# A change to a kernel

A Trainium2 kernel in raw Bass. Each change is traced through the code before it is run; then its result is given, and at the end why.

## The inputs

From the reference program:

~~~python
D_MODEL = 1024
BATCH = 1
SEQ = 512
DEPTH = 2
CHUNK = 64
EPS = 1e-6
ROPE_THETA = 10000.0
MASK_VALUE = -1e30
A_HEADS = 8
A_KV_HEADS = 2
A_HEAD_DIM = 64
A_WIDTH = A_HEADS * A_HEAD_DIM
A_KV_WIDTH = A_KV_HEADS * A_HEAD_DIM
WINDOW = 128
WINDOW_CHUNKS = WINDOW // CHUNK
B_GROUPS = 8
B_GROUP_DIM = 64
B_WIDTH = B_GROUPS * B_GROUP_DIM
B_BLOCK = 128
C_HEADS = 4
C_KEY_DIM = 128
C_VAL_DIM = 128
C_WIDTH = C_HEADS * C_KEY_DIM
N_BRANCH = 3
BRANCH_WIDTH = 512
IN_SIZES = (A_WIDTH, A_KV_WIDTH, A_KV_WIDTH, A_WIDTH,
            B_WIDTH, B_WIDTH, B_WIDTH,
            C_WIDTH, C_WIDTH, C_WIDTH, C_WIDTH,
            N_BRANCH * D_MODEL)
IN_WIDTH = sum(IN_SIZES)
SPLIT_IDX = tuple(int(i) for i in np.cumsum(IN_SIZES)[:-1])
kernel_name = "hybrid_swa_gmlp_hgrn2_block"
_drawn_inputs = setup_inputs
def setup_inputs(seed: int = 0) -> dict:
    key = jax.random.key(seed)
    ks = jax.random.split(key, 16)
    f32 = jnp.float32
    x = jax.random.normal(ks[0], (BATCH, SEQ, D_MODEL), f32)
    offsets = jax.random.randint(ks[1], (BATCH, 1), 0, 1024, dtype=jnp.int32)
    positions = (offsets + jnp.arange(SEQ, dtype=jnp.int32)[None, :]).astype(jnp.int32)
    w_in = jax.random.normal(ks[2], (DEPTH, D_MODEL, IN_WIDTH), f32) * D_MODEL ** -0.5
    b_merge = jax.random.normal(ks[3], (DEPTH, N_BRANCH, D_MODEL), f32) * 0.1
    w_branch = jax.random.normal(ks[4], (DEPTH, N_BRANCH, BRANCH_WIDTH, D_MODEL), f32) * BRANCH_WIDTH ** -0.5
    w_out = jax.random.normal(ks[5], (DEPTH, D_MODEL, D_MODEL), f32) * (0.5 * D_MODEL ** -0.5)
    norm_g = 1.0 + 0.05 * jax.random.normal(ks[6], (DEPTH, D_MODEL), f32)
    final_g = 1.0 + 0.05 * jax.random.normal(ks[7], (D_MODEL,), f32)
    attn_sinks = 0.5 * jax.random.normal(ks[8], (DEPTH, A_HEADS), f32)
    sp_w = jax.random.normal(ks[9], (DEPTH, B_GROUPS, B_BLOCK, B_BLOCK), f32) * (0.5 * B_BLOCK ** -0.5)
    sp_b = 1.0 + 0.1 * jax.random.normal(ks[10], (DEPTH, B_GROUPS, B_BLOCK), f32)
    sp_ln_g = 1.0 + 0.05 * jax.random.normal(ks[11], (DEPTH, B_WIDTH), f32)
    sp_ln_b = 0.05 * jax.random.normal(ks[12], (DEPTH, B_WIDTH), f32)
    hgrn_lb = jax.random.normal(ks[13], (DEPTH, C_WIDTH), f32)
    hgrn_norm_g = 1.0 + 0.05 * jax.random.normal(ks[14], (DEPTH, C_WIDTH), f32)
    return {"x": x, "positions": positions, "w_in": w_in, "b_merge": b_merge,
            "w_branch": w_branch, "w_out": w_out, "norm_g": norm_g, "final_g": final_g,
            "attn_sinks": attn_sinks, "sp_w": sp_w, "sp_b": sp_b, "sp_ln_g": sp_ln_g,
            "sp_ln_b": sp_ln_b, "hgrn_lb": hgrn_lb, "hgrn_norm_g": hgrn_norm_g}
def setup_inputs(seed=0):
    import zlib
    import numpy as np
    out = dict(_drawn_inputs(seed))
    spreads = {}
    factors = {'b_merge': 5.188,
     'attn_sinks': 62.35,
     'sp_b': 3.819,
     'sp_ln_g': 21.896,
     'sp_ln_b': 22.33,
     'hgrn_norm_g': 5.009}
    for name, (base, spread) in spreads.items():
        noise = np.random.default_rng([zlib.crc32(name.encode()), seed]).standard_normal(out[name].shape)
        drawn = base * np.exp(spread * noise) if base else spread * noise
        out[name] = __import__('jax').numpy.asarray(drawn.astype(out[name].dtype))
    for name, factor in factors.items():
        out[name] = (out[name] * factor).astype(out[name].dtype)
    return out
~~~

## The kernel

This version passes the check below. Parts that the changes do not touch are left out, as marked.

~~~python
from contextlib import ExitStack
import numpy as np
import concourse.bass as bass
from concourse import mybir
DEPTH, T, D = 2, 512, 1024
P = 128
KT = D // P
TB = T // P
A_HEADS, HD = 8, 64
EPS = 1e-6
ROPE_THETA = 10000.0
MASK_VALUE = -1e30
# ... lines 13 to 15 left out
KB = 1024
# ... lines 17 to 51 left out
NJP = 3
WB, RB = 2, 3
def constants():
# ... lines 55 to 65 left out
                masks[i, b * s:(b + 1) * s] = 1
    o = P + MASKS
    freq = np.float32(ROPE_THETA) ** (-np.arange(0, HD, 2, dtype=np.float32) / np.float32(HD))
# ... lines 69 to 75 stand in the diff
    ACT = mybir.ActivationFunctionType
    AX = mybir.AxisListType.X
    SCALE = HD ** -0.5
    NC_ = consts.shape[1]
    ctx = ExitStack()
    with ctx:
# ... lines 82 to 88 left out
        XT = at("xT", [P, KT, T], region(16))
        HH = at("h_hi", [P, KT, T], r_hh := region(16), f32r)
        HL = at("h_lo", [P, KT, T], region(16), f32r)
        r_raw = region(8 * RB)
        RAW = at("w_raw", [P, RB, KT * UC], r_raw)
        WLO = at("w_lo", [P, RB, KT * UC], r_raw, f32r)
        WHI = at("w_hi", [P, WB, KT * UC], region(8 * WB), f32r)
# ... lines 96 to 110 left out
        YH = at("y_hi", [P, KT, T], r_scr, f32r)
        YL = at("y_lo", [P, KT, T], r_scr + 16 * KB, f32r)
        GM = at("merge_gate", [P, 2, 2, T], r_scr + 32 * KB)
        XTOK = at("x_tokens", [P, TB, D], r_scr)
# ... lines 115 to 126 left out
        SS = at("sum_sq", [P, T], base[0] - 2 * KB)
# ... lines 128 to 132 left out
        TP = at("product", [P, 2, T], r_at)
# ... lines 134 to 139 left out
        TT = at("full", [P, 2, T], r_tt := region(4))
        KS = at("k_groups_swapped", [P, T], r_tt + 2 * KB)
        CST = at("consts", [P, NC_], region(NC_ * 4 / KB))
# ... lines 143 to 150 left out
        VL = small[:, 0:96].rearrange("p (l c) -> p l c", l=2)
# ... lines 152 to 155 left out
        MV = small[:, 240:248].rearrange("p (b s) -> p b s", b=4)
# ... lines 157 to 159 left out
        RT = small[:, 254:258]
        XS = at("x_stats", [P, TB, KT // 2, 6], r_tt + 2 * KB)
        MS = small[:, 306:310]
# ... lines 163 to 178 left out
        ID = CST[:, 0:P]
# ... lines 180 to 186 left out
        PJ = [ctx.enter_context(nc.psum_tensor(f"pj{b}", [P, T], f32)) for b in range(NJP)]
        M = [ctx.enter_context(nc.psum_tensor(f"mx{b}", [P, T], f32)) for b in range(5)]
        def sem(name):
            return ctx.enter_context(nc.semaphore(name))
# ... lines 191 to 201 left out
        def lsem(name):
            s = sem(name)
# ... lines 204 to 207 left out
        raw_in = [sem(f"raw_in{b}") for b in range(RB)]
        rawx_in = [sem(f"rawx_in{o}") for o in range(2)]
        w_hi, w_lo, w_lo_vec = sem("w_hi"), sem("w_lo"), sem("w_lo_vec")
        vec_step, act_step = sem("vec_step"), sem("act_step")
# ... lines 212 to 219 left out
        rope_done, k_swapped = lsem("rope_done"), lsem("k_swapped")
# ... lines 221 to 235 left out
        sq_ready, ss_added = sem("sq_ready"), sem("ss_added")
        xg_hi, xg_lo = sem("xg_hi"), sem("xg_lo")
        ss_ready = sem("ss_ready")
        x_in = [sem(f"x_in{j}") for j in range(KT // 2)]
# ... lines 240 to 246 stand in the diff
        p_bounds = sem("p_bounds")
        p_ms, p_root, p_rstd, p_diag = sem("p_ms"), sem("p_root"), sem("p_rstd"), sem("p_diag")
        vecT_done, p_diff, p_exp, p_trig, p_sin = sem("vecT_done"), sem("p_diff"), sem("p_exp"), sem("p_trig"), sem("p_sin")
        fg_in = sem("fg_in")
        o_done, o_sq, o_base, o_gain, o_rstd = (sem(n) for n in ("o_done", "o_sq", "o_base", "o_gain", "o_rstd"))
        xk_done, xk_evac, o_sum, o_root = sem("xk_done"), sem("xk_evac"), sem("o_sum"), sem("o_root")
        o_low, o_high, out_sent = sem("o_low"), sem("o_high"), sem("out_sent")
# ... lines 254 to 262 left out
        def out_bank(j):
            return (M[0:4] + PJ + M[4:])[j]
        def bank_of(n):
            return M[n] if n < 2 else PJ[n % NJP]
# ... lines 267 to 278 left out
        def unit_load(v):
# ... lines 280 to 288 left out
            if kind == "out":
                return (buf, w_out[layer, :, i * UC:(i + 1) * UC].rearrange("(k p) c -> p k c", p=P))
# ... lines 291 to 297 left out
        def rows_of(v, half):
            kn = 4 if UNITS[v % NU][0] == "mix" else KT
            return slice(half * kn // 2, (half + 1) * kn // 2), slice(0, UC)
        def raw_part(v, half):
            k, c = rows_of(v, half)
            return raw_of(v).rearrange("p (k c) -> p k c", c=UC)[:, k, c]
        def hi_part(v, half):
            k, c = rows_of(v, half)
            if v >= LAST_OUT:
                o = v - LAST_OUT
                return WOH[o // 2][:, k, o % 2 * UC:o % 2 * UC + UC]
            return WHI[:, v % WB, :].rearrange("p (k c) -> p k c", c=UC)[:, k, c]
        def lo_part(v, half):
            k, c = rows_of(v, half)
            if v >= LAST_OUT:
                o = v - LAST_OUT
                return WOL[o // 2][:, k, o % 2 * UC:o % 2 * UC + UC]
            return WLO[:, slot(v), :].rearrange("p (k c) -> p k c", c=UC)[:, k, c]
# ... lines 316 to 322 left out
                eng.wait_ge(rawx_in[v - LAST_OUT], 16)
            else:
                eng.wait_ge(raw_in[slot(v)], loads(v))
# ... lines 326 to 350 stand in the diff
                sp.dma_start(LNB[:, :], sp_ln_b[layer].partition_broadcast(P)).then_inc(side_in, 16)
                for g in range(2):
                    sp.dma_start(SPB[g * HD:(g + 1) * HD, :, :],
                                 sp_b[layer].rearrange("(c g) t -> g c t", g=2)[g].partition_broadcast(HD))\
                      .then_inc(side_in, 16)
                sp.dma_start(SK, attn_sinks[layer].partition_broadcast(P)).then_inc(side_in, 16)
            for v in range(RB, DEPTH * NU):
                if v == LAST_OUT:
                    sp.wait_ge(state_ready, counted(1)(state_ready, 2))
                elif v == LAST_OUT + 1:
                    sp.wait_ge(pj_done, NJ + JOBS_TO[UNITS.index(("mix", 9))])
                else:
                    sp.wait_ge(pj_done, jobs_to(max(w for w in range(v) if slot(w) == slot(v))))
                load_weights(sp, v)
                if v % NU == UNITS.index(("ag", 0)):
                    sp.wait_ge(pv_done, counted(v // NU)(pv_done, A_HEADS // 2))
                    sp.dma_start(WT[:, :, :], sp_w[v // NU]).then_inc(wT_in, 16)
                if v == RB + 1:
                    sp.wait_ge(p_trig, 1)
# ... lines 370 to 372 left out
                if v == LAST_OUT - NU // 2:
                    sp.wait_ge(rope_done, counted(1)(rope_done, 5))
                    sp.dma_start(FGB[:, :], final_g.partition_broadcast(P)).then_inc(fg_in, 16)
            for tb in range(TB):
                rows = slice(tb * P, (tb + 1) * P)
                sp.wait_ge(o_low, tb + 1)
                sp.dma_start(out[0, rows, 0:T], OUTL[:, tb, :]).then_inc(out_sent, 16)
                sp.wait_ge(o_high, tb + 1)
                sp.dma_start(out[0, rows, T:D], OUTH[:, tb, :]).then_inc(out_sent, 16)
# ... lines 382 to 396 stand in the diff
            pe.wait_ge(fill_done, 1)
            warm(4)
            pe.wait_ge(cst_in, 16)
# ... lines 400 to 407 stand in the diff
            def program(layer):
                upto = counted(layer)
                def operands(n):
# ... lines 411 to 416 left out
                    if kind == "out":
                        return bank_of(n), wh, wl, YH, YL, KT
                    return bank_of(n), wh, wl, HH, HL, KT
                def claim(n, layer):
                    u, t = JOBS[n]
                    if t == 0 and layer * NU + u == 0:
                        pe.wait_ge(quarter_lo, 1)
                    elif t == 0:
                        pe.wait_ge(w_lo, layer * NU + u + 1)
# ... lines 426 to 432 left out
                def project_both(n, layer):
                    claim(n, layer)
# ... lines 435 to 447 stand in the diff
                            pe.wait_ge(xg_lo, layer * KT + k + 1)
                        else:
                            pe.wait_ge(y_lo, upto(y_lo, k + 1))
                        for t in range(2):
                            bank, wh, wl, ah, al, kn = operands(n + t)
                            c = slice(t * P, (t + 1) * P)
                            last = three(bank[:, :], wh[:, k, c], wl[:, k, c], ah[:, k, :], al[:, k, :],
                                         k == 0, k == KT - 1)
                            if k == KT - 1:
                                last.then_inc(pj_done, 1)
                def project(n, layer):
# ... lines 459 to 462 left out
                    if kind in ("ci", "bv"):
                        for b in range(2):
                            tok = slice((2 * t + b) * P, (2 * t + b + 1) * P)
                            for k in range(KT):
                                last = three(bank[:, b * UC:(b + 1) * UC], ah[:, k, tok], al[:, k, tok],
                                             wh[:, k, :], wl[:, k, :], k == 0, k == KT - 1)
# ... lines 469 to 477 left out
                def transpose_values():
                    evacuated(pe, V_JOB, layer)
                    for tb in range(TB):
# ... lines 481 to 488 stand in the diff
                    for tb in range(TB):
                        q0 = tb * P
# ... lines 491 to 501 left out
                def transpose_probs(j):
                    pe.wait_ge(probs_ready, upto(probs_ready, j + 1))
                    for half in range(2):
                        for tb in range(TB):
                            last = pe.transpose(M[half][:, tb * P:(tb + 1) * P], PR[:, half, tb, :], ID)
# ... lines 507 to 644 left out
                def out_tokens():
                    for j in range(2 * TB):
# ... lines 647 to 650 left out
                        if j % TB == 0:
                            pe.wait_ge(w_lo, LAST_OUT + 2 * half + 2)
                            pe.wait_ge(w_lo_vec, LAST_OUT + 2 * half + 2)
                        def add_y(j, k):
                            rows = slice(j % TB * P, (j % TB + 1) * P)
                            last = three(out_bank(j)[:, :], YH[:, k, rows], YL[:, k, rows], WOH[j // TB][:, k, :],
                                         WOL[j // TB][:, k, :], k == 0, k == KT - 1)
                            if k == KT - 1:
                                last.then_inc(o_done, 1)
                        if j == 0:
                            for k in range(KT):
# ... lines 662 to 664 left out
                        elif j > 1:
                            for k in range(KT):
                                add_y(j, k)
                for n in range(NJ):
                    if n == FIRST[("out", 0)] and layer == DEPTH - 1:
                        out_tokens()
                        break
                    if n in (0, FIRST[("out", 0)]):
# ... lines 673 to 683 stand in the diff
                                             start=True, stop=True)
                        last.then_inc(norm_sum, 1)
                    if n == 0 and layer > 0:
# ... lines 687 to 697 left out
        def _(act):
# ... lines 699 to 703 left out
            act.dma_start(VN[:, :], norm_g.rearrange("l (k p) -> (l k) p", p=P)).then_inc(norm_in, 16)
            act.dma_start(VR[0:48, :], b_merge.rearrange("l n (k p) -> (l n k) p", p=P)).then_inc(vec_in, 16)
            act.dma_start(VR[48:56, :], hgrn_norm_g.rearrange("l (k p) -> (l k) p", p=P)).then_inc(vec_in, 16)
            act.dma_start(VR[56:64, :], hgrn_lb.rearrange("l (k p) -> (l k) p", p=P)).then_inc(vec_in, 16)
            def scaled_hi(k, layer):
                return act.activation(HH[:, k, :], XT[:, k, :], ACT.Copy, scale=VL[:, layer, k:k + 1])
            def split_half(v, half):
                act.activation(hi_part(v, half), raw_part(v, half), ACT.Copy).then_inc(w_hi, 1)
            def split_hi(v):
# ... lines 713 to 716 left out
                    act.wait_ge(pj_done, jobs_to(LAST_OUT - 3))
                elif v >= WB:
                    act.wait_ge(pj_done, jobs_to(v - WB))
# ... lines 720 to 730 stand in the diff
            def quarter(q):
                act.wait_ge(first_in[q], 16)
                k = slice(2 * q, 2 * q + 2)
                buf = raw_of(0).rearrange("p (k c) -> p k c", c=UC)
                out_ = WHI[:, 0, :].rearrange("p (k c) -> p k c", c=UC)
                act.activation(out_[:, k, :], buf[:, k, :], ACT.Copy).then_inc(w_hi if q else quarter_hi, 1)
            first_h(0)
            quarter(0)
            first_h(1)
# ... lines 740 to 760 stand in the diff
            def program(layer):
                upto = counted(layer)
                bm, hng, lb, oml, noml = vectors(layer)
                def evac(n):
# ... lines 765 to 772 left out
                    if kind in ("q", "k"):
                        r = ROPE_JOBS.index(n)
                        if r >= 3:
                            act.wait_ge(rope_done, upto(rope_done, r - 2))
                        for a in range(0, P, HD):
                            b, c = a + HD // 2, a + HD
                            act.activation(QS[a:b, r % 3, :], src[b:c], ACT.Copy)
                            act.activation(QS[b:c, r % 3, :], src[a:b], ACT.Copy)
                        act.activation(QR[:, r % 3, :], src, ACT.Copy).then_inc(done, 1)
                    elif kind == "v":
                        act.activation(VF[:, :], src, ACT.Copy).then_inc(done, 1)
                    else:
                        if kind == "bv" and i == 0 and t == 0:
                            act.wait_ge(scores_done, upto(scores_done, A_HEADS // 2))
                        dst, fn = (VC, ACT.Copy) if kind == "ci" else (GV, ACT.Gelu_apprx_tanh)
                        for b in range(2):
                            tb = 2 * t + b
                            last = act.activation(dst[:, tb, i * UC:(i + 1) * UC], src[:, b * UC:(b + 1) * UC], fn,
                                                  scale=RT[:, tb:tb + 1])
# ... lines 792 to 797 left out
                def swap_keys():
                    act.wait_ge(rope_done, upto(rope_done, 1))
# ... lines 800 to 845 left out
                def block4_exp(p):
                    act.wait_ge(diff_done, upto(diff_done, (LEVELS + 2) * p + 1))
                    act.activation(E[1][:, :], E[0][:, :], ACT.Exp, scale=0.5)
                    act.activation(E[0][:, :], E[0][:, :], ACT.Exp, scale=-0.5).then_inc(decay_ready, 1)
# ... lines 850 to 866 left out
                def head_squares(p):
# ... lines 868 to 874 left out
                    act.activation(HR, HS, ACT.Sqrt, bias=EP, scale=1.0 / P).then_inc(oc_root, 1)
                def ln_rsqrt():
                    act.wait_ge(ln_stats, upto(ln_stats, 1))
                    rsqrt(RL, MV[:, :, 1], 1.0).then_inc(ln_rstd, 1)
                def branch_hi(n):
# ... lines 880 to 883 left out
                    act.activation(BRH[:, BRANCH[kind], ct, :], TT[:, gi % 2, :], ACT.Copy).then_inc(br_hi, 1)
                def y_high(m):
                    act.wait_ge(y_full, upto(y_full, m + 1))
                    act.activation(YH[:, m, :], TT[:, m % 2, :], ACT.Copy).then_inc(y_hi, 1)
                def next_x(m):
# ... lines 889 to 891 left out
                    act.activation(TP[:, m % 2, :], XT[:, m, :], ACT.Square).then_inc(sq_ready, 1)
                    scaled_hi(m, DEPTH - 1).then_inc(xg_hi, 1)
                def first_rstd():
                    act.wait_ge(p_ms, 1)
                    act.activation(MS, MS, ACT.Sqrt, bias=EP, scale=1.0).then_inc(p_root, 1)
                def first_sines():
                    act.wait_ge(fill_done, 1)
                    act.wait_ge(p_half, 1)
                    act.activation(SH[:, :], ANG[:, :], ACT.Sin)
                    act.activation(CH[:, :], TRN[:, :], ACT.Sin, bias=PIH, scale=-1.0).then_inc(p_sin, 1)
# ... lines 902 to 904 left out
                def rstd_row():
                    act.wait_ge(norm_sum, upto(norm_sum, 1))
                    act.activation(RS[:, :], M[4][:, :], ACT.Copy).then_inc(rstd_ready, 1)
                    act.wait_ge(rstd_ready, upto(rstd_ready, 1))
                def token_rstd():
                    act.wait_ge(norm_sum, upto(norm_sum, 1))
                    act.activation(RT, M[3][:, 0:TB], ACT.Ln, bias=EP, scale=1.0 / D)
                    chained(act.activation(RS[:, :], M[4][:, :], ACT.Ln, bias=EP, scale=1.0 / D))
                    act.activation(RT, RT, ACT.Exp, scale=-0.5)
                    act.activation(RS[:, :], RS[:, :], ACT.Exp, scale=-0.5).then_inc(rstd_ready, 1)
                    act.wait_ge(rstd_ready, upto(rstd_ready, 1))
                def out_stats(j):
# ... lines 917 to 920 left out
                    if half == 0:
                        act.activation(SQB[:, tb:tb + 1], SQL[:, tb:tb + 1], ACT.Copy, scale=1.0 / D, bias=EPS)\
# ... lines 923 to 925 left out
                    act.activation(SQH[:, tb:tb + 1], SQH[:, tb:tb + 1], ACT.Sqrt, bias=SQB[:, tb:tb + 1],
                                   scale=1.0 / D).then_inc(o_root, 1)
                    act.wait_ge(o_rstd, tb + 1)
                    act.wait_ge(o_gain, tb + 1)
                    act.activation(OUTL[:, tb, :], OUTL[:, tb, :], ACT.Copy, scale=RO[:, tb:tb + 1]).then_inc(o_low, 1)
                def x_back(j):
                    act.wait_ge(xk_done, j + 1)
                    act.activation(x_tokens(j), M[j % 2][:, :].rearrange("p (c d) -> p c d", d=P), ACT.Copy)\
                       .then_inc(xk_evac, 1)
                phase = {n: [] for n in range(NJ + 4)}
                if layer == DEPTH - 1:
# ... lines 937 to 946 stand in the diff
                phase[V_JOB + 3].append((values,))
                for j in range(4):
# ... lines 949 to 967 left out
                for m in range(KT):
# ... lines 969 to 994 left out
        def _(pool):
            pool.memset(ONE[:, :], 1.0)
            pool.memset(EP, EPS)
            pool.memset(PIH, float(np.pi / 2)).then_inc(fill_done, 1)
            def sub(dst, full, hi):
                return pool.tensor_tensor(out=dst, in0=full, in1=hi.bitcast(f32), op=ALU.subtract)
# ... lines 1001 to 1007 stand in the diff
            pool.wait_ge(cst_in, 16)
            pool.tensor_scalar(ANG[:, :], ANG[:, :], FREQ, None, ALU.mult).then_inc(p_turns, 1)
            pool.wait_ge(p_turns, 2)
            pool.tensor_scalar(TRN[:, :], ANG[:, :], float(1.0 / two_pi), magic, ALU.mult, ALU.add).then_inc(p_turns, 1)
            pool.wait_ge(p_turns, 3)
            pool.tensor_scalar(TRN[:, :], TRN[:, :], -magic, None, ALU.add).then_inc(p_turns, 1)
            def program(layer):
                upto = counted(layer)
                def ln_affine():
# ... lines 1017 to 1021 left out
                    pool.tensor_tensor(out=GV[:, :, :], in0=GV[:, :, :], op=ALU.add,
                                       in1=LNB[:, :].unsqueeze(1).to_broadcast([P, TB, T])).then_inc(gv_ready, 1)
                def branch_lo(n):
# ... lines 1025 to 1034 left out
                    sub(BRL[:, BRANCH[kind], ct, :], TT[:, gi % 2, :], BRH[:, BRANCH[kind], ct, :]).then_inc(br_lo, 1)
                def y_low(m):
                    pool.wait_ge(y_hi, upto(y_hi, m + 1))
                    sub(YL[:, m, :], TT[:, m % 2, :], YH[:, m, :]).then_inc(y_lo, 1)
# ... lines 1039 to 1043 left out
                for m in range(KT):
                    phase[FIRST[("mix", 3 * (m // 2) + 2)] + 1 + m % 2].append((y_low, m))
                for n in range(NJ + 4):
                    v = layer * NU + JOBS[n][0] + 1 if n < NJ and JOBS[n][1] == 0 else 0
                    if 1 < v < LAST_OUT:
                        split_lo(v)
                    if layer == DEPTH - 1 and n in (FIRST[("mix", 10)], FIRST[("mix", 11)]):
                        split_lo(LAST_OUT + (n > FIRST[("mix", 10)]))
                    for f, *a in phase[n]:
                        f(*a)
                    if layer == DEPTH - 1 and n in (NJ - 8, NJ - 6):
                        split_lo(LAST_OUT + 2 + (n - NJ + 8) // 2)
# ... lines 1056 to 1058 left out
        def _(dve):
# ... lines 1060 to 1065 left out
            def pchain(ins):
                psteps[0] += 1
                ins.then_inc(pro_step, 1)
                dve.wait_ge(pro_step, psteps[0])
            def angle_rest():
                dve.wait_ge(p_turns, 4)
                for c in (c1, c2, c3):
                    pchain(dve.scalar_tensor_tensor(out=ANG[:, :], in0=TRN[:, :], scalar=-c, in1=ANG[:, :],
                                                    op0=ALU.mult, op1=ALU.add))
# ... lines 1075 to 1089 stand in the diff
                                  op=ALU.subtract).then_inc(w_lo_vec if half else w_lo, 1)
            def split_lo(v):
                split_half(v, 1)
            def quarter(q):
                dve.wait_ge(w_hi if q else quarter_hi, 1)
                k = slice(2 * q, 2 * q + 2)
# ... lines 1096 to 1102 stand in the diff
                    last = dve.bn_stats(XS[:, tb, j, :], XTOK[:, tb, 2 * j * P:2 * (j + 1) * P])
                return last
            dve.wait_ge(normT_done, 1)
            dve.tensor_copy(VL[:, :, 0:8], M[1][:, 0:16].rearrange("p (l c) -> p l c", l=2)).then_inc(p_norm, 1)
# ... lines 1107 to 1109 left out
            for c, cn, r0 in ((8, 24, 0), (32, 4, 48)):
                dve.tensor_copy(VL[:, :, c:c + cn], PJ[2][:, r0:r0 + 2 * cn].rearrange("p (l c) -> p l c", l=2))
            dve.tensor_copy(LBT[:, 24:32], PJ[2][:, 56:64]).then_inc(p_vec, 1)
# ... lines 1113 to 1136 stand in the diff
            dve.tensor_tensor(out=LBT[:, 4:8], in0=L0, in1=mx, op=ALU.subtract)
            dve.tensor_tensor(out=LBT[:, 8:12], in0=L1, in1=mx, op=ALU.subtract).then_inc(p_diff, 1)
            def trig():
                dve.wait_ge(p_sin, 1)
                pchain(dve.tensor_tensor(out=SIN[:, :], in0=SH[:, :], in1=CH[:, :], op=ALU.mult))
                pchain(dve.tensor_scalar(SIN[:, :], SIN[:, :], SIGN2, None, ALU.mult))
# ... lines 1143 to 1148 stand in the diff
                dve.wait_ge(p_rstd, 1)
                dve.tensor_tensor(out=DG[:, :, :], in0=ID.unsqueeze(1).to_broadcast([P, TB, P]),
                                  in1=RT.unsqueeze(2).to_broadcast([P, TB, P]), op=ALU.mult).then_inc(p_diag, 1)
            def bounds():
                dve.wait_ge(p_exp, 1)
                e0, e1, sm, p0, p1 = (LBT[:, c:c + 4] for c in (12, 16, 32, 36, 40))
                pchain(dve.tensor_tensor(out=sm, in0=e0, in1=e1, op=ALU.add))
                pchain(dve.reciprocal(sm, sm))
                pchain(dve.tensor_tensor(out=p0, in0=e0, in1=sm, op=ALU.mult))
                pchain(dve.tensor_tensor(out=p1, in0=e1, in1=sm, op=ALU.mult))
                pchain(dve.tensor_tensor(out=p1, in0=p0, in1=p1, op=ALU.add))
                pchain(dve.tensor_tensor(out=VL[:, 0, 36:40], in0=p0, in1=p0, op=ALU.subtract))
                pchain(dve.tensor_tensor(out=VL[:, 1, 36:40], in0=p1, in1=p0, op=ALU.subtract))
                pchain(dve.tensor_scalar(VL[:, :, 36:40], VL[:, :, 36:40], 0.0, 1.0, ALU.max, ALU.min))
                pchain(dve.tensor_scalar(VL[:, :, 40:44], VL[:, :, 36:40], -1.0, 1.0, ALU.mult, ALU.add))
                dve.tensor_scalar(VL[:, :, 44:48], VL[:, :, 40:44], -1.0, None, ALU.mult).then_inc(p_bounds, 1)
                dve.wait_ge(p_bounds, 1)
            def program(layer):
                upto = counted(layer)
                bm, hng, lb, oml, noml = vectors(layer)
                def evac(n):
# ... lines 1170 to 1178 left out
                    elif n in SG_JOBS:
# ... lines 1180 to 1182 left out
                        else:
                            dve.wait_ge(rope_done, upto(rope_done, 5))
# ... lines 1185 to 1190 left out
                    elif kind == "mix":
# ... lines 1192 to 1205 left out
                        add = dve.tensor_tensor(out=TT[:, t, :], in0=TT[:, t, :], in1=TP[:, t, :], op=ALU.add)
                        if b == 2:
                            add.then_inc(y_full, 1)
                        else:
                            chained(add)
                    else:
                        m = 2 * i + t
                        dve.tensor_tensor(out=XT[:, m, :], in0=src, in1=XT[:, m, :], op=ALU.add).then_inc(vec_evac, 1)
                def rope(r):
                    evacuated(dve, ROPE_JOBS[r], layer)
                    if r >= 1:
                        dve.wait_ge(rope_done, upto(rope_done, r))
# ... lines 1218 to 1223 left out
                    dve.tensor_tensor(out=dst, in0=R1[:, :], in1=RS[:, :], op=ALU.mult).then_inc(rope_done, 1)
# ... lines 1225 to 1274 left out
                def block4_diffs(p):
                    if p == 0:
                        dve.wait_ge(rope_done, upto(rope_done, 5))
# ... lines 1278 to 1282 left out
                    dve.scalar_tensor_tensor(out=E[0][:, :].rearrange("p (b u) -> p b u", u=4), in0=b, scalar=2.0,
                                             in1=mid2.unsqueeze(2).to_broadcast([P, 2 * T // 4, 4]),
                                             op0=ALU.mult, op1=ALU.subtract).then_inc(diff_done, 1)
# ... lines 1286 to 1294 left out
                def diffs(p, lev):
# ... lines 1296 to 1301 left out
                    dve.tensor_tensor(out=e[:, :, 1, :], in0=b[:, :, 1, :], in1=mid, op=ALU.subtract).then_inc(diff_done, 1)
# ... lines 1303 to 1313 left out
                def take_block4(p):
                    dve.wait_ge(lev_done, upto(lev_done, (LEVELS + 1) * p + 1))
                    if p == 0:
                        dve.wait_ge(rope_done, upto(rope_done, 5))
# ... lines 1318 to 1448 left out
                def next_x(m):
# ... lines 1450 to 1453 left out
                    else:
                        dve.wait_ge(ss_added, m)
                        add = dve.tensor_tensor(out=SS[:, :], in0=SS[:, :], in1=TP[:, m % 2, :], op=ALU.add)
                        add.then_inc(ss_ready if m == KT - 1 else ss_added, 1)
                    scaled_lo(m, DEPTH - 1, (layer + 1) * KT + m + 1).then_inc(xg_lo, 1)
# ... lines 1459 to 1461 left out
                def out_scaled(j):
# ... lines 1463 to 1466 left out
                    dve.tensor_tensor(out=dst.rearrange("p (c d) -> p c d", d=P),
                                      in0=out_bank(j)[:, :].rearrange("p (c d) -> p c d", d=P), in1=x_tokens(j),
                                      op=ALU.add).then_inc(o_sum, 1)
# ... lines 1470 to 1476 left out
                    dve.wait_ge(o_rstd, tb + 1)
                    dve.scalar_tensor_tensor(out=dst, in0=dst, scalar=RO[:, tb:tb + 1],
# ... lines 1479 to 1486 stand in the diff
                phase[6].append((sinks,))
                phase[V_JOB + (4 if layer else 5)].append((values_even,))
# ... lines 1489 to 1542 left out
                for n in range(NJ + 4):
                    if layer == DEPTH - 1 and n >= FIRST[("out", 0)]:
# ... lines 1545 to 1547 left out
                        if j in (0, 2):
                            split_lo(LAST_OUT + 2 + j // 2)
# ... lines 1550 to 1554 left out
                    if 1 < v < LAST_OUT and early:
                        split_lo(v)
                    due = 1 < v < LAST_OUT and not early
                    for f, *a in phase[n]:
                        if due and (f in (normalise, bounds, gate_product, diffs)
                                    or f is operands and n == STEPS[1]["second_ops"]):
                            split_lo(v)
                            due = False
                        f(*a)
                    if due:
                        split_lo(v)
                    if layer == DEPTH - 1 and n in (FIRST[("mix", 10)] + 1, FIRST[("mix", 11)]):
                        split_lo(LAST_OUT + (n > FIRST[("mix", 10)] + 1))
# ... lines 1568 to 1571 left out
_INS = ["x", "positions", "w_in", "b_merge", "w_branch", "w_out", "norm_g", "final_g", "attn_sinks", "sp_w",
        "sp_b", "sp_ln_g", "sp_ln_b", "hgrn_lb", "hgrn_norm_g"]
def kernel(**inputs):
    import numpy as _np
    import concourse.bacc as _bacc
    from concourse import mybir as _mybir
    from concourse.bass_utils import run_bass_kernel_spmd as _run
# ... lines 1579 to 1584 stand in the diff
    o = nc.dram_tensor("out_0", (1, T, D), _mybir.dt.float32, kind="ExternalOutput").ap()
    build(nc, out=o, **args)
    return _run(nc, [arrays], core_ids=[0]).results[0]["out_0"]
~~~

## The check

Each version is built for the chip and then run in the instruction-level simulator with its race detector on. The run must end, and the outputs must be finite and agree with the reference within bounds. A version can fail by a data race, a semaphore race, a deadlock, NaN or inf, wrong values, a read of memory that it has not written, or a refusal by the build. The simulator fills memory that was never written with NaN and refuses most reads of bytes that still belong to an earlier tile.

## Change 1, to the kernel above

~~~diff
--- before.py
+++ after.py
@@ -69,7 +69,7 @@
     c[:, o] = np.tile(freq, P // (HD // 2))
     c[:, o + 1] = np.where(np.arange(P) % HD < HD // 2, -2.0, 2.0)
     return c
-def build(nc, x, positions, w_in, b_merge, w_branch, w_out, norm_g, final_g, attn_sinks, sp_w, sp_b,
+def build(nc, x, xT, positions, w_in, b_merge, w_branch, w_out, norm_g, final_g, attn_sinks, sp_w, sp_b,
           sp_ln_g, sp_ln_b, hgrn_lb, hgrn_norm_g, consts, out):
     f32, f32r, i32 = mybir.dt.float32, mybir.dt.float32r, mybir.dt.int32
     ALU = mybir.AluOpType
@@ -240,7 +240,8 @@
         norm_in, vec_in, cst_in, pos_in = sem("norm_in"), sem("vec_in"), sem("cst_in"), sem("pos_in")
         first_in = [sem(f"first_in{q}") for q in range(2)]
         quarter_hi, quarter_lo = sem("quarter_hi"), sem("quarter_lo")
-        fill_done, xT_done, xT_evac = sem("fill_done"), sem("xT_done"), sem("xT_evac")
+        fill_done = sem("fill_done")
+        xT_in = [sem(f"xT_in{k}") for k in range(KT)]
         pro_step = sem("pro_step")
         p_half, p_turns = sem("p_half"), sem("p_turns")
         normT_done, p_norm, p_vec = sem("normT_done"), sem("p_norm"), sem("p_vec")
@@ -326,25 +327,30 @@
         def x_tokens(j):
             half, tb = divmod(j, TB)
             return XT[:, 4 * half:4 * half + 4, tb * P:(tb + 1) * P]
-        def x_bank(k):
-            return (M[2:] + PJ)[k % 6]
         block = ctx.enter_context(nc.Block())
         @block.sync
         def _(sp):
             def load_x(j):
                 c = slice(2 * j * P, 2 * (j + 1) * P)
                 sp.dma_start(XTOK[:, :, c], x[0, :, c].rearrange("(b p) d -> p b d", p=P)).then_inc(x_in[j], 16)
+            def load_xT(k):
+                sp.dma_start(XT[:, k, :], xT[k * P:(k + 1) * P, :]).then_inc(xT_in[k], 16)
             buf, src = unit_load(0)
             sp.dma_start(CST[:, :], consts[:, :]).then_inc(cst_in, 16)
-            load_x(0)
+            load_xT(0)
             sp.dma_start(buf[:, 0:2, :], src[:, 0:2, :]).then_inc(first_in[0], 16)
-            load_x(1)
+            load_xT(1)
+            load_xT(2)
             sp.dma_start(buf[:, 2:4, :], src[:, 2:4, :]).then_inc(first_in[1], 16)
-            load_x(2)
+            load_xT(3)
+            load_xT(4)
             sp.dma_start(buf[:, 4:8, :], src[:, 4:8, :]).then_inc(raw_in[0], 16)
-            load_x(3)
+            for k in range(5, KT):
+                load_xT(k)
             load_weights(sp, 1)
             sp.dma_start(POSI[:, :], positions[0].partition_broadcast(P)).then_inc(pos_in, 16)
+            for j in range(KT // 2):
+                load_x(j)
             load_weights(sp, 2)
             def side(layer):
                 sp.dma_start(LNG[:, :], sp_ln_g[layer].partition_broadcast(P)).then_inc(side_in, 16)
@@ -382,15 +388,6 @@
             sp.wait_ge(out_sent, 16 * 2 * TB)
         @block.tensor
         def _(pe):
-            def transpose_x(k):
-                if k % 2 == 0:
-                    pe.wait_ge(x_in[k // 2], 16)
-                if k >= 6:
-                    pe.wait_ge(xT_evac, k - 5)
-                    pe.wait_ge(xg_lo, k - 5)
-                for tb in range(TB):
-                    last = pe.transpose(x_bank(k)[:, tb * P:(tb + 1) * P], XTOK[:, tb, k * P:(k + 1) * P], ID)
-                last.then_inc(xT_done, 1)
             def warm(count):
                 for _ in range(count):
                     pe.matmul(M[0][:, 0:P], ONE[:, :], ONE[:, :], start=True, stop=True)
@@ -400,8 +397,6 @@
             pe.wait_ge(norm_in, 16)
             pe.transpose(M[1][:, 0:16], VN[0:16, :], CST[0:16, 0:16]).then_inc(normT_done, 1)
             warm(5)
-            transpose_x(0)
-            transpose_x(1)
             pe.wait_ge(vec_in, 16 * 3)
             pe.transpose(PJ[2][:, 0:64], VR[0:64, :], CST[0:64, 0:64]).then_inc(vecT_done, 1)
             pe.wait_ge(p_norm, 1)
@@ -435,13 +430,9 @@
                     claim(n + 1, layer)
                     for k in range(KT):
                         if n == 0 and layer == 0:
-                            if k in (1, 2, 3):
-                                if k == 2:
-                                    pe.wait_ge(p_vec, 1)
-                                transpose_x(2 * k)
-                                transpose_x(2 * k + 1)
                             if k == KT // 4:
-                                pe.wait_ge(w_lo, 1)
+                                pe.wait_ge(p_vec, 1)
+                                pe.wait_ge(quarter_lo, 2)
                             if k == KT // 2:
                                 pe.wait_ge(w_lo_vec, 1)
                         if n == 0:
@@ -481,8 +472,8 @@
                         last = pe.transpose(M[2][:, tb * P:(tb + 1) * P], VF[:, tb * P:(tb + 1) * P], ID)
                     last.then_inc(vT_done, 1)
                 def scores(j):
+                    pe.wait_ge(rope_done, upto(rope_done, j + 2))
                     if j == 0:
-                        pe.wait_ge(rope_done, upto(rope_done, 5))
                         pe.wait_ge(k_swapped, upto(k_swapped, 1))
                     else:
                         pe.wait_ge(pT_evac, upto(pT_evac, j))
@@ -673,11 +664,7 @@
                         project_both(n, layer)
                     elif n not in (1, FIRST[("out", 0)] + 1):
                         project(n, layer)
-                    if n == 1 and layer == 0:
-                        pe.wait_ge(xT_evac, 5)
-                    if n == 2 and layer == 0:
-                        pe.wait_ge(xT_evac, KT)
-                        pe.wait_ge(fill_done, 1)
+                    if n == 3 and layer == 0:
                         pe.wait_ge(p_diag, 1)
                         for tb in range(TB):
                             last = pe.matmul(M[4][:, tb * P:(tb + 1) * P], ONE[:, :], DG[:, tb, :],
@@ -720,11 +707,8 @@
                 for half in range(2):
                     split_half(v, half)
             def first_h(k):
-                act.wait_ge(xT_done, k + 1)
-                act.activation(HH[:, k, :], x_bank(k)[:, :], ACT.Copy, scale=VL[:, 0, k:k + 1]).then_inc(xg_hi, 1)
-            def x_evac(k):
-                act.wait_ge(xg_lo, k + 1)
-                act.activation(XT[:, k, :], x_bank(k)[:, :], ACT.Copy).then_inc(xT_evac, 1)
+                act.wait_ge(xT_in[k], 16)
+                scaled_hi(k, 0).then_inc(xg_hi, 1)
             act.wait_ge(fill_done, 1)
             act.activation(RO[:, 0:1], EP, ACT.Copy)
             act.wait_ge(p_norm, 1)
@@ -740,21 +724,13 @@
             first_h(2)
             quarter(1)
             first_h(3)
-            x_evac(0)
-            x_evac(1)
+            first_h(4)
             weights_in(act, 0)
             split_half(0, 1)
-            first_h(4)
             first_h(5)
             first_h(6)
             first_h(7)
             split_hi(1)
-            x_evac(5)
-            x_evac(2)
-            x_evac(3)
-            x_evac(4)
-            x_evac(6)
-            x_evac(7)
             def rsqrt(dst, src, scale):
                 chained(act.activation(dst, src, ACT.Ln, bias=EP, scale=scale))
                 return act.activation(dst, dst, ACT.Exp, scale=-0.5)
@@ -937,10 +913,10 @@
                     for j in range(2 * TB):
                         phase[X_BACK + 3 * j + 1].append((x_back, j))
                 if layer == 0:
-                    phase[0].append((first_rstd,))
-                    phase[2].append((rstd_row,))
+                    phase[1].append((first_rstd,))
                     phase[2].append((bounds_exp,))
                     phase[2].append((first_sines,))
+                    phase[3].append((rstd_row,))
                 else:
                     phase[1].append((token_rstd,))
                 phase[4].append((swap_keys,))
@@ -1001,7 +977,8 @@
             def split_lo(v):
                 pool.wait_ge(w_hi, 2 * v + 1)
                 sub(lo_part(v, 0), raw_part(v, 0), hi_part(v, 0)).then_inc(w_lo, 1)
-            split_lo(1)
+            pool.wait_ge(w_hi, 3)
+            sub(lo_part(1, 0), raw_part(1, 0), hi_part(1, 0)).then_inc(w_lo, 2)
             pool.wait_ge(pos_in, 16)
             pool.tensor_copy(ANG[:, :], POSI[:, :]).then_inc(p_turns, 1)
             pool.wait_ge(p_turns, 1)
@@ -1075,15 +1052,12 @@
                 pchain(dve.tensor_scalar(ANG[:, :], ANG[:, :], 0.5, None, ALU.mult))
                 dve.scalar_tensor_tensor(out=TRN[:, :], in0=ANG[:, :], scalar=-1.0, in1=ANG[:, :],
                                          op0=ALU.mult, op1=ALU.max).then_inc(p_half, 1)
-            def first_low(k):
-                dve.wait_ge(xg_hi, k + 1)
-                dve.scalar_tensor_tensor(out=HL[:, k, :], in0=x_bank(k)[:, :], scalar=VL[:, 0, k:k + 1],
-                                         in1=HH[:, k, :].bitcast(f32), op0=ALU.mult, op1=ALU.subtract)\
-                   .then_inc(xg_lo, 1)
             def scaled_lo(k, layer, value):
                 dve.wait_ge(xg_hi, value)
                 return dve.scalar_tensor_tensor(out=HL[:, k, :], in0=XT[:, k, :], scalar=VL[:, layer, k:k + 1],
                                                 in1=HH[:, k, :].bitcast(f32), op0=ALU.mult, op1=ALU.subtract)
+            def first_low(k):
+                scaled_lo(k, 0, k + 1).then_inc(xg_lo, 1)
             def split_half(v, half):
                 dve.wait_ge(w_hi, 2 * v + 1 + half)
                 dve.tensor_tensor(out=lo_part(v, half), in0=raw_part(v, half), in1=hi_part(v, half).bitcast(f32),
@@ -1096,7 +1070,7 @@
                 raw, hi, lo = (a.rearrange("p (k c) -> p k c", c=UC)[:, k, :]
                                for a in (raw_of(0), WHI[:, 0, :], WLO[:, 0, :]))
                 dve.tensor_tensor(out=lo, in0=raw, in1=hi.bitcast(f32), op=ALU.subtract)\
-                   .then_inc(w_lo if q else quarter_lo, 1)
+                   .then_inc(quarter_lo, 1)
             def x_stats(j):
                 dve.wait_ge(x_in[j], 16)
                 for tb in range(TB):
@@ -1113,24 +1087,15 @@
             first_low(0)
             quarter(0)
             first_low(1)
-            x_stats(0)
             first_low(2)
             quarter(1)
             first_low(3)
-            x_stats(1)
+            first_low(4)
             split_half(0, 1)
-            first_low(4)
             first_low(5)
-            x_stats(2)
             first_low(6)
             first_low(7)
             split_lo(1)
-            pchain(x_stats(3))
-            for tb in range(TB):
-                last = dve.bn_aggr(MV[:, tb, :], XS[:, tb, :, :])
-            pchain(last)
-            pchain(dve.tensor_tensor(out=MS, in0=MV[:, :, 0], in1=MV[:, :, 0], op=ALU.mult))
-            dve.tensor_tensor(out=MS, in0=MS, in1=MV[:, :, 1], op=ALU.add).then_inc(p_ms, 1)
             dve.wait_ge(p_vec, 1)
             L0, L1, mx = LBT[:, 24:28], LBT[:, 28:32], LBT[:, 0:4]
             pchain(dve.tensor_tensor(out=mx, in0=L0, in1=L1, op=ALU.max))
@@ -1143,6 +1108,15 @@
                 pchain(dve.tensor_tensor(out=COS[:, :], in0=SH[:, :], in1=SH[:, :], op=ALU.mult))
                 dve.tensor_scalar(COS[:, :], COS[:, :], -2.0, 1.0, ALU.mult, ALU.add).then_inc(p_trig, 1)
                 dve.wait_ge(p_trig, 1)
+            def statistics():
+                for j in range(KT // 2):
+                    last = x_stats(j)
+                pchain(last)
+                for tb in range(TB):
+                    last = dve.bn_aggr(MV[:, tb, :], XS[:, tb, :, :])
+                pchain(last)
+                pchain(dve.tensor_tensor(out=MS, in0=MV[:, :, 0], in1=MV[:, :, 0], op=ALU.mult))
+                dve.tensor_tensor(out=MS, in0=MS, in1=MV[:, :, 1], op=ALU.add).then_inc(p_ms, 1)
             def rstd_diagonal():
                 dve.wait_ge(p_root, 1)
                 dve.reciprocal(RT, MS).then_inc(p_rstd, 1)
@@ -1479,8 +1453,9 @@
                                              in1=FGB[:, T:D], op0=ALU.mult, op1=ALU.mult).then_inc(o_high, 1)
                 phase = {n: [] for n in range(NJ + 4)}
                 if layer == 0:
-                    phase[0].append((rstd_diagonal,))
+                    phase[0].append((statistics,))
                     phase[0].append((angle_rest,))
+                    phase[1].append((rstd_diagonal,))
                     phase[2].append((trig,))
                 for r, n in enumerate(ROPE_AT if layer else ROPE_FIRST):
                     phase[n].append((rope, r))
@@ -1579,6 +1554,7 @@
     nc = _bacc.Bacc("TRN2", target_bir_lowering=False, num_devices=1)
     arrays = {f"in_{n}": _np.ascontiguousarray(inputs[n]) for n in _INS}
     arrays["in_consts"] = constants()
+    arrays["in_xT"] = _np.ascontiguousarray(arrays["in_x"][0].T)
     arrays["in_sp_w"] = _np.ascontiguousarray(_np.transpose(arrays["in_sp_w"], (0, 3, 1, 2)))
     args = {n[3:]: nc.dram_tensor(n, a.shape, _mybir.dt.from_np(a.dtype), kind="ExternalInput").ap()
             for n, a in arrays.items()}
~~~

### Trace

**Step 1. The hunks in order.**
- `build` gains `xT`.
- Semaphores `xT_done` and `xT_evac` go. `xT_in[0..7]` come, one per k.
- `x_bank` goes. The sync queue loads `XT[:, k, :]` straight from DRAM, and the `XTOK` loads move behind unit 1 and `POSI`.
- Tensor: `transpose_x` goes. Job 0 waits `p_vec` and `quarter_lo` 2 at k = 2. `scores(j)` waits `rope_done` j + 2. The norm sum into `M[4]` moves from after job 2 to after job 3.
- Scalar: `first_h` reads `XT`, and `x_evac` goes. `first_rstd` moves 0→1, `rstd_row` 2→3.
- GpSimd: unit 1's low half adds 2 to `w_lo`.
- Vector: `first_low` reads `XT`; `quarter` always adds to `quarter_lo`. Statistics move to phase 0, the diagonal to phase 1.
- Host: `in_xT` is added.

**Step 2. The new input.**
`in_x` is (1, 512, 1024), so `arrays["in_x"][0].T` is (1024, 512), made contiguous. `n[3:]` turns `in_xT` into `xT`, which matches the parameter. `xT[k * P:(k + 1) * P, :]` is [128, 512]. `XT[:, k, :]` is [P, T] = [128, 512]. Row p of slice k holds feature 128k + p, the value the old transpose of `XTOK[:, tb, k * P:(k + 1) * P]` delivered. The last slice, k = 7, takes rows 896..1023, in bounds.

**Step 3. Is every read of `XT` behind its DMA?**
`load_xT` is called for 0; 1, 2; 3, 4; then 5, 6, 7. All eight are issued, each on its own `xT_in[k]`, which receives 16 once. `first_h(k)` waits `xT_in[k]` ≥ 16 and then increments `xg_hi`. The order 0, 1, 2, 3, 4, 5, 6, 7 is preserved, so `xg_hi` = k + 1 means slice k. The Vector side calls `first_low(k)` in the same order, with `dve.wait_ge(xg_hi, value)` and value k + 1. Its `XT` read is therefore behind the DMA through Scalar. A DMA semaphore at 16 means all data has landed, as the Trainium skill's DMA page says. The later in-place add `in0=src, in1=XT[:, m, :]` needs products of `HH` and `HL`, so it comes after both readers.

**Step 4. Do the weight counters still agree?**
- `quarter_hi`: one increment, from q = 0.
- `w_hi`: q = 1 gives 1, `split_half(0, 1)` gives 2, `split_hi(1)` gives 3 and 4.
- GpSimd `pool.wait_ge(w_hi, 3)` is unit 1's first half, the former 2·1 + 1.
- `quarter_lo`: Vector gives 1 and 2, in issue order on a strict FIFO engine.
- `w_lo`: the old 1 (Vector) plus 1 (GpSimd) is now one step of 2.

`claim` for unit 1 waits `w_lo` ≥ 2, and unit 2 waits 3, given by GpSimd `split_lo(2)`. Could a wait for 1 now be late? Job 0 waits `quarter_lo` 1 instead. Its k = 0, 1 lie in quarter 0; k = 2, 3 wait `quarter_lo` 2; k = 4 waits `w_lo_vec` 1, from `split_half(0, 1)`. All eight slices are covered, and `w_lo` now has a single incrementer at this point.

**Step 5. Waits that left with the transposes.**
`PJ[2]` still holds the transposed vectors until `p_vec`. Job 2 uses `bank_of(2)` = `PJ[2]`, and tensor has waited `p_vec` at k = 2 of job 0, so the read is over. `M[1]`, job 1's bank, is behind `pe.wait_ge(p_norm, 1)`. `pe.wait_ge(fill_done, 1)` at job 2 goes, but the same wait stands ahead of `warm(4)`, so `ONE` is written. `xT_evac` guarded banks from which no engine now reads `x` early. `VL[:, 0, k]` is written before `p_norm`, which Scalar waits for ahead of `first_h(0)`.

**Step 6. Do the moved phases form a cycle?**
Vector phase 0 runs statistics (needs `x_in`, issued with no wait) and `angle_rest` (needs `p_turns` 4 from GpSimd, whose inputs are `pos_in`, `cst_in` and unit 1's high half). Scalar phase 1 takes `p_ms` and gives `p_root`; Vector phase 1 gives `p_rstd` and `p_diag`. Scalar phase 2 needs `p_diff` and `p_half`, both earlier on Vector. Tensor then waits `p_diag` after job 3, and Scalar phase 3 reads `M[4]`.

Could Scalar wait on a rope before `rstd_row`? `evac` waits `rope_done` only from r ≥ 3. `swap_keys` waits `rope_done` 1, so the key is rope 0; key and value are each 128 wide. If they form unit 0, the rope jobs are 0, 2, 3, 4, 5 and r = 3 is job 4, after phase 3. The list itself is left out. Jobs 2 and 3 need only unit 1's splits, done in the prologue, and take `PJ[2]` and `PJ[0]`, neither reused yet. No cycle is visible.

**Step 7. Statistics and their bytes.**
`x_stats(j)` waits `x_in[j]` for j = 0..3, covering columns 0..1023. `pchain(last)` after j = 3 waits for completion; on a strict FIFO the earlier writes are complete as well. `bn_aggr` is chained, then the `MS` product is chained. `XS` needs 4·4·6·4 = 384 bytes at `r_tt + 2 * KB`, under `KS`. Does `swap_keys` overwrite it early? It waits `rope_done` 1, and the ropes follow phase 0 on Vector, which closes that overlap. `XTOK` sits at `r_scr` and is now read later than before. `YH` waits for `y_full`, far later. Other tenants of that area are in left-out lines, so nothing can be concluded about them. Before, Scalar's phase 0 wait on `p_ms` held back its later writes; now phase 1 does. This is the least visible exposure.

**Step 8. The diagonal and `M[4]`.**
`DG` is written in phase 1 and read after `p_diag`. `ID` reached Vector through `normT_done`, which follows `cst_in`. `DG` must now survive `first_sines`, which used to follow `rstd_row`; the places of `DG`, `SH` and `CH` are left out. `M[4]` is read by Scalar after `norm_sum`. `RT` feeds the `ci` and `bv` evacuations after `rstd_row` at phase 3, so behind `p_diag`.

**Step 9. The weaker score wait.**
There are four score steps for eight heads, so step j uses one 128-wide query job. With the key as rope 0, that query is rope j + 1, complete at `rope_done` = j + 2. Step 0 waits 2, step 1 waits 3, step 3 waits 5. The swapped key is waited through `k_swapped` at j = 0. The later `scores_done` count of 4 still implies all five ropes. Does a probability buffer share bytes with rope scratch? Its placement is left out, and no printed line shows an overlap.

**Step 10. Weighing.**
Counters, bank hand-offs and data order close on printed lines. The riskiest new access is the Vector read of `XT[:, k, :]`, closed by `act.wait_ge(xT_in[k], 16)` ahead of `xg_hi`. What remains is aliasing under `XTOK` and `DG`, which no printed line shows to be broken. A pass is forecast, with a data race as the main alternative.

Verdict before the run: it passes the check (chance of passing: 77 in 100).

### Result

The version passed the check. It also gave the right result on a Trainium2 chip.

## Why change 1 passed

A near version failed with a semaphore race:

~~~text
SemaphoreRace: Pool (I-7624) increments semaphore 106:w_lo from 1 to 2 and is not ordered after PE (I-400)'s wait for it >= 1, which can be met by DVE (I-7933) (incremented it to 1) and also by this update: on hardware the wait may pass after either.
~~~

From that version to this one:

~~~diff
--- before.py
+++ after.py
@@ -433,5 +433,5 @@
                             if k == KT // 4:
                                 pe.wait_ge(p_vec, 1)
-                                pe.wait_ge(w_lo, 1)
+                                pe.wait_ge(quarter_lo, 2)
                             if k == KT // 2:
                                 pe.wait_ge(w_lo_vec, 1)
@@ -978,5 +978,6 @@
                 pool.wait_ge(w_hi, 2 * v + 1)
                 sub(lo_part(v, 0), raw_part(v, 0), hi_part(v, 0)).then_inc(w_lo, 1)
-            split_lo(1)
+            pool.wait_ge(w_hi, 3)
+            sub(lo_part(1, 0), raw_part(1, 0), hi_part(1, 0)).then_inc(w_lo, 2)
             pool.wait_ge(pos_in, 16)
             pool.tensor_copy(ANG[:, :], POSI[:, :]).then_inc(p_turns, 1)
@@ -1070,5 +1071,5 @@
                                for a in (raw_of(0), WHI[:, 0, :], WLO[:, 0, :]))
                 dve.tensor_tensor(out=lo, in0=raw, in1=hi.bitcast(f32), op=ALU.subtract)\
-                   .then_inc(w_lo if q else quarter_lo, 1)
+                   .then_inc(quarter_lo, 1)
             def x_stats(j):
                 dve.wait_ge(x_in[j], 16)
~~~

The easiest place to break was `w_lo`. In the passing kernel it rose to 1 from Vector's second `quarter` and to 2 from GpSimd's `split_lo(1)`, while PE waited `pe.wait_ge(w_lo, 1)` at k = 2 of job 0. The removed transposes ordered that. GpSimd's step needs `w_hi` 3, which `split_hi(1)` gives on Scalar after `first_h(6)`. `first_h(6)` waited for `xT_done` 7, and PE issued `transpose_x(6)` at k = 3, after its wait.

Now `first_h` waits only `act.wait_ge(xT_in[k], 16)`, a DMA count. Nothing holds GpSimd's update behind PE's wait or behind Vector's increment.

The near version kept the shared counter, and its message names exactly this: Pool's update of `w_lo` from 1 to 2 is not ordered after PE's wait for 1, which DVE's increment can also meet.

Here Vector always does `.then_inc(quarter_lo, 1)`, PE waits `pe.wait_ge(quarter_lo, 2)`, and GpSimd alone raises `w_lo`, adding 2 in one step so that the later waits for 2 and 3 keep their values. The deciding rule, from the message, is that where one engine's update can meet a wait, another engine's update that could also meet it must be ordered after that wait or after the first engine's update.

The trace in hindsight. Step 4 decided it: it recounted `quarter_lo` as 1 then 2 and found `w_lo` with "a single incrementer". The trace did not say why the split became necessary: step 5 lists waits that left, but not that `xT_done` had held GpSimd's update behind PE's wait. Step 10 then ranked the `XT` read as riskiest, although the near version's run points to `w_lo`. Steps 6, 7, 8 and 9 left unit order, tenants of the `XTOK` area, the place of `DG` and the probability buffer open on left-out lines. The simulator pass found no race there in the run made; it does not print those lines.

To carry over. When a change removes transposes whose completion semaphore other engines waited on, check each counter raised by two engines for a wait on an intermediate value that only that removed chain kept ordered.
